# A change to a kernel

A Trainium2 kernel in Tile for eight cores. Each change is traced through the code before it is run; then its result is given, and at the end why.

## The inputs

From the reference program:

~~~python
D_MODEL = 1024
BATCH = 1
SEQ = 1024
DEPTH = 2
CTX_LEN = 256
GRID_W = 64
HGRN_HEADS = 8
HGRN_HEAD_DIM = D_MODEL // HGRN_HEADS
CHUNK = 64
CONV_WIDTH = 3
FFN_HIDDEN = ((8 * D_MODEL + 3 * 256 - 1) // (3 * 256)) * 256
N_HGRN_LAYERS = (DEPTH + 1) // 2
N_CONV_LAYERS = DEPTH // 2
N_MOD = 6
EPS = 1e-6
F_FLOOR = 1e-6
kernel_name = "hybrid_hgrn2_shortconv_dit_trunk"
_drawn_inputs = setup_float32
def setup_float32(seed: int = 0) -> dict:
    key = jax.random.key(0)
    ks = jax.random.split(key, 16)
    d = D_MODEL
    def nrm(k, shape, scale):
        return scale * jax.random.normal(k, shape, jnp.float32)
    return {
        "x": nrm(ks[0], (BATCH, SEQ, d), 1.0),
        "c": nrm(ks[1], (BATCH, d), 1.0),
        "ctx": nrm(ks[2], (BATCH, CTX_LEN, d), 1.0),
        "c_ctx": nrm(ks[3], (d,), 1.0),
        "ada_w": nrm(ks[4], (DEPTH, d, N_MOD * d), 0.5 * d ** -0.5),
        "ada_b": nrm(ks[5], (DEPTH, N_MOD * d), 0.01),
        "norm_w": 1.0 + nrm(ks[6], (DEPTH, 4, d), 0.05),
        "hgrn_w_in": nrm(ks[7], (N_HGRN_LAYERS, d, 5 * d), d ** -0.5),
        "hgrn_w_out": nrm(ks[8], (N_HGRN_LAYERS, d, d), d ** -0.5),
        "hgrn_gnorm": 1.0 + nrm(ks[9], (N_HGRN_LAYERS, HGRN_HEAD_DIM), 0.05),
        "hgrn_lb": 1.0 + nrm(ks[10], (N_HGRN_LAYERS, HGRN_HEADS * HGRN_HEAD_DIM), 0.5),
        "conv_w_in": nrm(ks[11], (N_CONV_LAYERS, d, 3 * d), d ** -0.5),
        "conv_w": nrm(ks[12], (N_CONV_LAYERS, CONV_WIDTH, d), CONV_WIDTH ** -0.5),
        "conv_w_out": nrm(ks[13], (N_CONV_LAYERS, d, d), d ** -0.5),
        "ffn_w_in": nrm(ks[14], (DEPTH, d, 2 * FFN_HIDDEN), d ** -0.5),
        "ffn_w_out": nrm(ks[15], (DEPTH, FFN_HIDDEN, d), FFN_HIDDEN ** -0.5),
    }
def setup_float32(seed=0):
    import zlib
    import numpy as np
    out = dict(_drawn_inputs(seed))
    spreads = {}
    factors = {'ctx': 37.297, 'c_ctx': 26.881, 'hgrn_gnorm': 8.731}
    for name, (base, spread) in spreads.items():
        noise = np.random.default_rng([zlib.crc32(name.encode()), seed]).standard_normal(out[name].shape)
        drawn = base * np.exp(spread * noise) if base else spread * noise
        out[name] = __import__('jax').numpy.asarray(drawn.astype(out[name].dtype))
    for name, factor in factors.items():
        out[name] = (out[name] * factor).astype(out[name].dtype)
    return out
def setup_inputs():
    return {k: jnp.asarray(v).astype(jnp.bfloat16) for k, v in setup_float32(0).items()}
~~~

## The kernel

This version passes the check below.

~~~python
import numpy as np
import ml_dtypes
import concourse.bass as bass
import concourse.tile as tile
from concourse import mybir
from concourse.masks import make_identity
from concourse.libnrt import PhysicalAddress, logical_to_physical_core_id, get_dma_mask_from_physical
A = mybir.AluOpType
AF = mybir.ActivationFunctionType
F32 = mybir.dt.float32
BF = mybir.dt.bfloat16
I32 = mybir.dt.int32
U8 = mybir.dt.uint8
ALL = [list(range(8))]
PSUM = bass.MemoryType.PSUM
EPS = 1e-6
def input_shard_spec():
    return {
        "ffn_w_out": (None, "hbm", None),
        "conv_w_out": (None, "hbm", None),
        "conv_w": (None, None, "hbm"),
    }
def kernel(tc, ins, outs):
    nc = tc.nc
    ii, tt = np.arange(128)[:, None] % 32, np.arange(256)[None, :] % 32
    mask_np = np.zeros((128, 5, 256), np.uint8)
    for l in range(5):
        b = 1 << l
        mask_np[:, l, :] = (ii // (2 * b) == tt // (2 * b)) & (ii // b != tt // b)
    dmask_np = (ii == tt).astype(ml_dtypes.bfloat16)
    mask_d = nc.inline_tensor(mask_np, "mask_c")
    dmask_d = nc.inline_tensor(dmask_np, "dmask_c")
    pid_a = nc.scalar.partition_id()
    V, ACT, PE, PL = nc.vector, nc.scalar, nc.tensor, nc.gpsimd
    pc = tc.alloc_tile_pool(name="pc", bufs=1)
    pH = tc.alloc_tile_pool(name="pH", bufs=1, side="right")
    pA = tc.alloc_tile_pool(name="pA", bufs=1, side="right")
    a2a = pc.tile([128, 8, 128], BF, name="a2a")
    G1 = pc.tile([128, 8, 2, 2], F32, name="G1")
    G2 = pc.tile([128, 8, 10], F32, name="G2")
    hcs = [[pc.tile([128, 2, 8, 64], BF, name=f"hc{s}{h}") for h in range(2)] for s in range(3)]
    yrs = [[[pc.tile([128, 4, 64], BF, name=f"yr{s}{h}{k}") for k in range(2)] for h in range(2)] for s in range(3)]
    hx = [pA.tile([128, 8, 2, 160], BF, name=f"hx{k}") for k in range(4)]
    wf = pc.tile([128, 8, 1024], BF, name="wf")
    barG = pc.tile([128, 8, 1], F32, name="barG")
    shared = [a2a[:], G1[:], G2[:], hx[0][:], hx[1][:], hx[2][:], hx[3][:]] + [t[:, 1] for p in hcs for t in p] + [t[:] for p in yrs for q in p for t in q] + [wf[:], barG[:]]
    ident = pc.tile([128, 128], BF, name="ident")
    make_identity(nc, ident[:])
    mask = pH.tile([128, 5, 256], U8, name="mask")
    dmask = pH.tile([128, 256], BF, name="dmask")
    epsb = pc.tile([128, 1], F32, name="epsb")
    V.memset(epsb[:], EPS)
    ones = pc.tile([128, 128], BF, name="ones")
    V.memset(ones[:], 1.0)
    with tc.collective(replica_groups=ALL, shared_outs=shared, sems=14) as cc:
        semi = iter(range(14))
        p2s = cc.sems[0:6]
        p2i = iter(range(99))
        def p2p(*pairs):
            ss = [p2s[next(p2i) % 6] for _ in pairs]
            for arm in tc.SwitchCoreId([mybir.EngineType.Pool], n=128):
                me = arm.pa
                peer = PhysicalAddress(me.node_id, me.rid, me.pnc ^ 1)
                m = get_dma_mask_from_physical(me.phys, peer.phys)
                for (dst, src), s in zip(pairs, ss):
                    cc.remote_dma(dst, src, remote_sem=s, pid=peer.pnc, routing_id=peer.rid, dma_engine_mask=m)
            for (dst, src), s in zip(pairs, ss):
                cc.wait_inc(s, 16, acquire=[dst])
        OUTK = ([slice(0, 512), slice(512, 1024)], [slice(0, 256), slice(256, 640), slice(640, 1024)])
        def to_first(dst, src, hp, src_h):
            fks = OUTK[src_h]
            ss = [cc.sems[next(semi)] for _ in fks]
            for arm in tc.SwitchCoreId([mybir.EngineType.Pool], n=256):
                base = arm.logical - arm.logical % 8
                nd = arm.pa.node_id
                first = logical_to_physical_core_id(base, nd)
                pa = PhysicalAddress.from_phys(first)
                masks = [get_dma_mask_from_physical(logical_to_physical_core_id(base + r, nd), first) for r in range(1, 8)]
                r = arm.logical % 8
                for fk, s in zip(fks, ss):
                    if r == 0:
                        cc.wait_inc(s, sum(bin(m).count("1") for m in masks), acquire=[dst[hp, 1:8, fk]])
                    else:
                        cc.remote_dma(dst[hp, r, fk], src[hp, fk], remote_sem=s, pid=pa.pnc, routing_id=pa.rid,
                                      dma_engine_mask=masks[r - 1])
        def newton(pool, ss, shape, n, tag, out=None):
            m = pool.tile(shape, F32, name=tag + "m", tag=tag + "m")
            V.tensor_scalar(m[:], ss, 1.0 / n, EPS, A.mult, A.add)
            t = pool.tile(shape, F32, name=tag + "t", tag=tag + "t")
            y = pool.tile(shape, F32, name=tag + "y", tag=tag + "y")
            V.tensor_scalar(y[:].bitcast(I32), m[:].bitcast(I32), -0.5, 0x5f3759df, A.mult, A.add)
            for it in range(2):
                V.scalar_tensor_tensor(t[:], y[:], -0.5, y[:], A.mult, A.mult)
                V.tensor_tensor(t[:], t[:], m[:], A.mult)
                V.scalar_tensor_tensor(y[:] if it == 0 or out is None else out, t[:], 1.5, y[:], A.add, A.mult)
            return y
        ps = tc.alloc_tile_pool(name="ps1", bufs=1, space=PSUM)
        def mmt():
            return ps.tile([128, 512], F32, name="mm", tag="mm", bufs=3)
        def sct(n=64):
            return ps.tile([128, 8, n], F32, name="sc", tag="sc", bufs=2)
        def tpt():
            return ps.tile([128, 1024], BF, name="tp", tag="tp", bufs=3)
        DEPTH = 3
        issued = []
        def raw(i):
            return getattr(i, "ins", i)
        hold = []
        ET = mybir.EngineType
        ms = tc.manual_schedule(engines={ET.PE, ET.Activation, ET.DVE, ET.Pool})
        ms.__enter__()
        def dma(out, in_, depth=DEPTH):
            i = nc.sync.dma_start(out, in_)
            i = getattr(i, "ins", i)
            while hold:
                tc.add_manual_dep(i, hold.pop().name, mybir.DependencyInfo(
                    mybir.DependencyClass.Sync, mybir.DependencyReason.DATA), reason="after the gather is ready")
            if len(issued) >= depth:
                tc.add_manual_dep(i, issued[-depth].name, mybir.DependencyInfo(
                    mybir.DependencyClass.Sync, mybir.DependencyReason.DATA), reason="pace")
            issued.append(i)
        pdma = nc.gpsimd.dma_start
        sdma = nc.sync.dma_start
        cr = pA.tile([16, 128], BF, name="cr")
        sdma(cr[0:8, :], ins["c"][0].rearrange("(j p) -> j p", p=128))
        sdma(cr[8:16, :], ins["c_ctx"][:].rearrange("(j p) -> j p", p=128))
        pid = nc.sync.partition_id()
        par = pid % 2
        ada0 = pA.tile([128, 8, 256], BF, name="ada0", tag="adc", bufs=3)
        adaw = [ins["ada_w"][l].rearrange("(j p) f -> p j f", p=128) for l in range(2)]
        sdma(ada0[:], adaw[0][:, :, bass.ds(pid * 256, 256)])
        xown = pH.tile([128, 1024], BF, name="xown")
        cown = pA.tile([32, 1024], BF, name="cown")
        nc.scalar.dma_start(xown[:], ins["x"][0, bass.ds(pid_a * 128, 128), :])
        nc.scalar.dma_start(cown[:], ins["ctx"][0, bass.ds(pid_a * 32, 32), :])
        nwr = pA.tile([64, 128], BF, name="nwr")
        pdma(nwr[:], ins["norm_w"].rearrange("l n (j p) -> (l n j) p", p=128))
        abr = pA.tile([96, 128], BF, name="abr")
        pdma(abr[:], ins["ada_b"].rearrange("l (j p) -> (l j) p", p=128))
        W = [pA.tile([128, 8, 128], BF, name=f"W{t}") for t in range(5)]
        win = ins["hgrn_w_in"][0].rearrange("(j p) f -> p j f", p=128)
        def wload(t):
            dma(W[t][:], win[:, :, bass.ds(t * 1024 + pid * 128, 128)])
        wload(2)
        cvr = pA.tile([13, 128], BF, name="cvr")
        pdma(cvr[0:12, :], ins["conv_w"][0].rearrange("w (j p) -> (w j) p", p=128))
        pdma(cvr[12:13, :], ins["hgrn_gnorm"][:, :])
        pdma(mask[:], mask_d[:, :, :])
        pdma(dmask[:], dmask_d[:, :])
        def fin_load(l, j0, pool, tag, n=4, depth=DEPTH):
            t = pool.tile([128, n, 2, 1408], BF, name=f"fi{l}{j0}", tag=tag)
            w = ins["ffn_w_in"][l].rearrange("(j p) f -> p j f", p=128)
            for j in range(n):
                for g in range(2):
                    dma(t[:, j, g, :], w[:, j0 + j, bass.ds(par * 1408 + g * 2816, 1408)], depth)
            return [t[:, j] for j in range(n)]
        def ffn_out_load(l, pool, tag, ks=range(0, 11, 2), t=None):
            if t is None:
                t = pool.tile([128, 11, 1024], BF, name=f"fo{l}", tag=tag)
            w = ins["ffn_w_out"][l].rearrange("(j p) f -> p j f", p=128)
            for k in ks:
                dma(t[:, k:min(11, k + 2), :], w[:, k:min(11, k + 2), :])
            return t
        tp = tpt()
        PE.transpose(tp[:, 0:16], cr[:, :], ident[0:16, 0:16])
        csig = pA.tile([128, 16], F32, name="csig")
        ACT.activation(csig[:], tp[:, 0:16], AF.Sigmoid)
        scT = pA.tile([128, 2, 8], BF, name="scT")
        V.tensor_tensor(scT[:].rearrange("p a b -> p (a b)"), tp[:, 0:16], csig[:], A.mult)
        ssx = pA.tile([128, 2], F32, name="ssx")
        V.memset(ssx[:], 1.0)
        xn = pA.tile([128, 1024], BF, name="xn")
        cn = pA.tile([32, 1024], BF, name="cn")
        rx = pA.tile([128, 128], BF, name="rx")
        rc = pA.tile([32, 32], BF, name="rc")
        ACT.activation(xn[:], xown[:], AF.Square, accum_out=ssx[:, 0:1])
        V.scalar_tensor_tensor(cn[:], cown[:], 1.0, cown[:], A.mult, A.mult, accum_out=ssx[0:32, 1:2])
        mp = mmt()
        for blk in range(2):
            for j in range(8):
                PE.matmul(mp[:, blk * 2:blk * 2 + 2], ada0[:, j, blk * 128:(blk + 1) * 128], scT[:, :, j],
                          start=(j == 0), stop=(j == 7))
        m1 = pA.tile([128, 2, 2], F32, name="m1")
        hold.append(raw(ACT.activation(m1[:].rearrange("p a b -> p (a b)"), mp[:, 0:4], AF.Copy)))
        wload(0)
        s = cc.sems[next(semi)]
        inc = cc.remote_dma_broadcast_einops(G1[:], m1[:], remote_sem=s, repeat="R p a b -> S p R a b")
        cc.wait_inc(s, inc, acquire=[G1[:]])
        r = newton(pA, ssx[:], [128, 2], 1024.0, "nx")
        V.tensor_scalar(rx[:], ident[:], r[:, 0:1], None, A.mult)
        V.tensor_scalar(rc[:], ident[0:32, 0:32], r[0:32, 1:2], None, A.mult)
        tp = tpt()
        PE.transpose(tp[:, 0:64], nwr[:, :], ident[0:64, 0:64])
        PE.transpose(tp[:, 64:160], abr[:, :], ident[0:96, 0:96])
        PE.transpose(tp[:, 160:173], cvr[:, :], ident[0:13, 0:13])
        txs = [mmt(), mmt()]
        tcs = [tpt()[:].bitcast(F32) for _ in range(2)]
        for k in range(2):
            for j in range(4 * k, 4 * k + 4):
                PE.matmul(txs[k][:, (j % 4) * 128:(j % 4) * 128 + 128], xown[:, j * 128:(j + 1) * 128], rx[:], start=True, stop=True)
            for j in range(4 * k, 4 * k + 4):
                PE.matmul(tcs[k][:, (j % 4) * 32:(j % 4) * 32 + 32], cown[:, j * 128:(j + 1) * 128], rc[:], start=True, stop=True)
        wt = sct()[:].rearrange("p a b -> p (a b)")
        for _ in range(7):
            PE.matmul(wt, ident[:], xown[:, 0:512], start=True, stop=True)
        cst = pc.tile([128, 173], F32, name="cst")
        ACT.activation(cst[:], tp[:, 0:173], AF.Copy)
        cst2 = cst[:, 160:173]
        nw = cst[:, 0:64].rearrange("p (l n j) -> p l n j", l=2, n=4)
        ab = cst[:, 64:160]
        mod1 = pH.tile([128, 2, 16], F32, name="mod1")
        aS = pH.tile([128, 2, 8], F32, name="aS")
        for c in range(2):
            V.tensor_tensor(mod1[:, c, :], G1[:].rearrange("p r a b -> p (r a) b")[:, :, c], ab[:, 0:16], A.add)
        for c in range(2):
            V.scalar_tensor_tensor(aS[:, c, :], mod1[:, c, 8:16], 1.0, nw[:, 0, 0, :], A.add, A.mult)
        ho = [pA.tile([128, 2, 160], BF, name=f"ho{k}") for k in range(4)]
        for k in range(4):
            for j2 in range(2):
                j = 2 * k + j2
                last = V.tensor_scalar(ho[k][:, j2, 32:160], txs[k // 2][:, (j % 4) * 128:(j % 4 + 1) * 128], aS[:, 0, j:j + 1],
                                       mod1[:, 0, j:j + 1], A.mult, A.add)
                ACT.activation(ho[k][:, j2, 0:32], tcs[k // 2][:, (j % 4) * 32:(j % 4 + 1) * 32], AF.Identity,
                               bias=mod1[:, 1, j:j + 1], scale=aS[:, 1, j:j + 1])
            s = cc.sems[next(semi)]
            inc = cc.remote_dma_broadcast_einops(hx[k][:], ho[k][:], remote_sem=s, repeat="R p a b -> S p R a b")
            cc.wait_inc(s, inc, acquire=[hx[k][:]])
        hold.append(getattr(last, "ins", last))
        dg = [[None] * 4 for _ in range(3)]
        for w_ in range(3):
            for i in range(4):
                t = pc.tile([128, 128], BF, name=f"dg{w_}{i}")
                V.tensor_scalar(t[:], ident[:], cst2[:, w_ * 4 + i:w_ * 4 + i + 1], None, A.mult)
                dg[w_][i] = t
        us = []
        for k in range(2):
            u = pc.tile([128, 2, 66], BF, name=f"u{k}")
            PL.memset(u[:], 0.0)
            us.append(u)
        wload(3)
        wload(1)
        adc = []
        def adc_load(q):
            t = pA.tile([128, 8, 256], BF, name=f"adc{q}", tag="adc", bufs=3)
            if q < 2:
                dma(t[:], adaw[0][:, :, bass.ds(pid * 512 + 2048 + 256 * q, 256)])
            else:
                dma(t[:], adaw[1][:, :, bass.ds(pid * 768 + 256 * (q - 2), 256)])
            adc.append(t)
        adc_load(0)
        adc_load(1)
        wload(4)
        adc_load(2)
        wout = wf
        wo_d = ins["hgrn_w_out"][0].rearrange("(j p) f -> p j f", p=128)
        f0in = fin_load(0, 0, pc, "fA0")
        F = [pH.tile([128, 1280], F32, name=f"F{d}") for d in range(2)]
        K = [pH.tile([128, 1280], BF, name=f"K{d}") for d in range(2)]
        Q = [pH.tile([128, 1024], BF, name=f"Q{d}") for d in range(2)]
        q0 = pH.tile([128, 1024], BF, name="q0")
        vt = pH.tile([128, 10, 128], BF, name="vt")
        gs = pH.tile([128, 8, 128], BF, name="gs")
        hcx = pA.tile([128, 8, 256], BF, name="hcx")
        for k in range(4):
            PL.tensor_copy(hcx[:, 2 * k:2 * k + 2, :].rearrange("p j (r t) -> p j r t", r=8),
                           hx[k][:, :, :, 0:32].rearrange("p r j t -> p j r t"))
        def tok(j, n):
            return hcx[:, j, :] if n == 0 else hx[j // 2][:, 4 * n - 4:4 * n, j % 2, 32:160]
        def tchunk(j, i):
            return hcx[:, j, i * 128:(i + 1) * 128] if i < 2 else hx[j // 2][:, i - 2, j % 2, 32:160]
        def proj_mm(p, t, n, j0, j1):
            for j in range(j0, j1):
                PE.matmul(p[:, 0:256] if n == 0 else p[:], W[t][:, j, :], tok(j, n), start=(j == 0), stop=(j == 7))
        cols = [(0, 256), (256, 768), (768, 1280)]
        def gate_evac(p, d, n):
            lo, hi = cols[n]
            ACT.activation(F[d][:, lo:hi], p[:, 0:hi - lo], AF.Sigmoid)
            ACT.activation(K[d][:, lo:hi], p[:, 0:hi - lo], AF.Sigmoid, scale=-1.0)
            if n == 0:
                V.tensor_scalar(F[d][:, lo:hi], F[d][:, lo:hi], 1e-6, None, A.max)
        def qmul(d, n):
            f = F[d][:, 256 + 512 * n:768 + 512 * n]
            V.scalar_tensor_tensor(Q[d][:, 512 * n:512 * n + 512], f, 1e-6, q0[:, 512 * n:512 * n + 512], A.max, A.mult)
            V.tensor_scalar(f, f, 1e-6, None, A.max)
        P = pH.tile([128, 8, 128], BF, name="P")
        Pc = pH.tile([128, 256], BF, name="Pc")
        Pd = pH.tile([128, 256], BF, name="Pd")
        T = [F[d][:, 256:] for d in range(2)]
        RC = [pH.tile([128, 256], F32, name=f"RC{d}") for d in range(2)]
        one1 = pH.tile([128, 1], F32, name="one1")
        V.memset(one1[:], 1.0)
        KTc = [pH.tile([128, 2, 128], BF, name=f"KTc{d}") for d in range(2)]
        KTx = [F[d][:, 256:768].bitcast(BF).rearrange("p (a b) -> p a b", a=8) for d in range(2)]
        S0 = [pH.tile([128, 128], BF, name=f"S0{d}") for d in range(2)]
        def blocks(lhs, rhs, view=None):
            t = sct(32)
            for c in range(8):
                for q in range(4):
                    o = c * 128 + q * 32
                    ov, rv = t[q * 32:(q + 1) * 32, c, :], rhs[:, o:o + 32]
                    if view is not None:
                        ov, rv = view(ov), view(rv)
                    PE.matmul(ov, lhs[:, 256 + o:256 + o + 32], rv, start=True, stop=True)
            return t[:].rearrange("p a b -> p (a b)")
        def diag(d):
            t = blocks(K[d], q0)
            if d == 0:
                ACT.activation(Pc[:], t, AF.Copy)
            else:
                V.tensor_tensor(Pd[:], t, dmask[:], A.mult)
        def level(d, l):
            b = 1 << l
            def vw(a, k=1 - d):
                return a.rearrange("p (n two b) -> p n two b", two=2, b=b)[:, :, k, :]
            if l < 5:
                t = blocks(K[d], Q[d], vw)
            elif l == 5:
                t = sct(32)
                for c in range(8):
                    for q in (d, d + 2):
                        o = c * 128 + q * 32
                        o2 = c * 128 + (q ^ 1) * 32
                        PE.matmul(t[q * 32:(q + 1) * 32, c, :], K[d][:, 256 + o:256 + o + 32], Q[d][:, o2:o2 + 32],
                                  start=True, stop=True)
            else:
                t = sct(64)
                for c in range(8):
                    o, o2 = c * 128 + d * 64, c * 128 + (1 - d) * 64
                    PE.matmul(t[d * 64:(d + 1) * 64, c, :], K[d][:, 256 + o:256 + o + 64], Q[d][:, o2:o2 + 64],
                              start=True, stop=True)
            n = 1024 // (2 * b)
            tv = T[d].rearrange("p (n two) -> p n two", two=2)
            qv, kv = vw(Q[d][:]), vw(K[d][:, 256:], d)
            if l < 6:
                V.tensor_tensor(qv, qv, tv[:, :, d:d + 1].to_broadcast([128, n, b]), A.mult)
            PL.tensor_tensor(kv, kv, tv[:, :, 1 - d:2 - d].to_broadcast([128, n, b]), A.mult)
            tn = pH.tile([128, n], F32, name=f"T{l}{d}", tag=f"T{l % 2}{d}")
            V.tensor_tensor(tn[:], tv[:, :, 0], tv[:, :, 1], A.mult)
            T[d] = tn[:]
            if l < 5:
                V.copy_predicated(vw(Pc[:]), vw(mask[:, l, :]), vw(t))
            elif l == 5:
                for q in (d, d + 2):
                    ACT.activation(P[q * 32:(q + 1) * 32, :, (q ^ 1) * 32:(q ^ 1) * 32 + 32],
                                   t[q * 32:(q + 1) * 32, :, :], AF.Copy)
            else:
                ACT.activation(P[d * 64:(d + 1) * 64, :, (1 - d) * 64:(1 - d) * 64 + 64], t[d * 64:(d + 1) * 64, :, :], AF.Copy)
                qlast[d] = (qv, tv)
        qlast = [None, None]
        def q_last(d):
            qv, tv = qlast[d]
            PL.tensor_tensor(qv, qv, tv[:, :, d:d + 1].to_broadcast([128, 8, 64]), A.mult)
        def ctx_scan(d):
            if d == 0:
                V.tensor_tensor_scan(RC[0][:, ::-1], F[0][:, 255::-1], one1[:].to_broadcast([128, 256]), 1.0, A.mult, A.mult)
                PL.tensor_tensor(K[0][:, 0:255], K[0][:, 0:255], RC[0][:, 1:256], A.mult)
            else:
                V.tensor_tensor_scan(RC[1][:], F[1][:, 0:256], one1[:].to_broadcast([128, 256]), 1.0, A.mult, A.mult)
                PL.tensor_tensor(K[1][:, 1:256], K[1][:, 1:256], RC[1][:, 0:255], A.mult)
        def ctx_turn(d):
            tp = tpt()
            for i in range(2):
                PE.transpose(tp[:, i * 128:(i + 1) * 128], K[d][:, i * 128:(i + 1) * 128], ident[:])
            ACT.activation(KTc[d][:].rearrange("p a b -> p (a b)"), tp[:, 0:256], AF.Copy)
        def ctx_state(d):
            p = mmt()
            for i in range(2):
                PE.matmul(p[:, 0:128], KTc[d][:, i, :], vt[:, i, :], start=(i == 0), stop=(i == 1))
            ACT.activation(S0[d][:], p[:, 0:128], AF.Copy)
        m2 = pH.tile([128, 10], F32, name="m2")
        xres = pc.tile([128, 8, 128], F32, name="xres")
        def fill_v(i0):
            n = min(4, 10 - i0)
            p = mmt()
            for i in range(n):
                for j in range(8):
                    PE.matmul(p[:, i * 128:(i + 1) * 128], tchunk(j, i0 + i), W[1][:, j, :],
                              start=(j == 0), stop=(j == 7))
                if i == n - 1:
                    ACT.activation(vt[:, i0:i0 + n, :].rearrange("p a b -> p (a b)"), p[:, 0:n * 128], AF.Copy)
                yield
        def fill_g(i0):
            p = tpt()[:].bitcast(F32)
            for i in range(4):
                for j in range(8):
                    PE.matmul(p[:, i * 128:(i + 1) * 128], tchunk(j, 2 + i0 + i), W[4][:, j, :],
                              start=(j == 0), stop=(j == 7))
                if i == 3:
                    ACT.activation(gs[:, i0:i0 + 4, :].rearrange("p a b -> p (a b)"), p, AF.Silu)
                yield
        def fill_m(q):
            p = tpt()[:].bitcast(F32)
            for i in range(2):
                for j in range(8):
                    PE.matmul(p[:, i:i + 1], adc[q][:, j, i * 128:i * 128 + 128], scT[:, 0, j:j + 1],
                              start=(j == 0), stop=(j == 7))
            ACT.activation(m2[:, 2 * q:2 * q + 2], p[:, 0:2], AF.Copy)
            if q < 2:
                adc_load(q + 3)
            if q == 1:
                f0in.extend(fin_load(0, 4, pc, "fA1"))
                for k in range(4):
                    dma(wout[:, 2 * k:2 * k + 2, :], wo_d[:, 2 * k:2 * k + 2, :])
            yield
        def fill_x():
            tp = tpt()
            for j in range(8):
                PE.transpose(tp[:, j * 128:(j + 1) * 128], xown[:, j * 128:(j + 1) * 128], ident[:])
            ACT.activation(xres[:].rearrange("p a b -> p (a b)"), tp[:], AF.Copy)
            yield
        def fillers():
            yield from fill_m(0)
            yield from fill_m(1)
            yield from fill_v(0)
            yield from fill_v(4)
            yield from fill_v(8)
            yield from fill_g(0)
            yield from fill_g(4)
            yield from fill_m(2)
            yield from fill_m(3)
            yield from fill_m(4)
        fillg = fillers()
        def fill(n):
            for _ in range(n):
                next(fillg, None)
        pz = [mmt() for _ in range(3)]
        pq = [sct()[:].rearrange("p a b -> p (a b)") for _ in range(2)]
        for j in range(0, 6, 2):
            for n in (1, 2):
                proj_mm(pz[n], 2, n, j, j + 2)
            for n in range(2):
                proj_mm(pq[n], 0, n + 1, j, j + 2)
        proj_mm(pz[1], 2, 1, 6, 8)
        gate_evac(pz[1], 0, 1)
        proj_mm(pq[0], 0, 1, 6, 8)
        ACT.activation(q0[:, 0:512], pq[0], AF.Copy, scale=128.0 ** -0.5)
        qmul(0, 0)
        proj_mm(pz[2], 2, 2, 6, 8)
        gate_evac(pz[2], 0, 2)
        proj_mm(pq[1], 0, 2, 6, 8)
        ACT.activation(q0[:, 512:1024], pq[1], AF.Copy, scale=128.0 ** -0.5)
        qmul(0, 1)
        pb = mmt()
        proj_mm(pb, 3, 1, 0, 8)
        gate_evac(pb, 1, 1)
        diag(0)
        qmul(1, 0)
        pb = mmt()
        proj_mm(pb, 3, 2, 0, 8)
        gate_evac(pb, 1, 2)
        level(0, 0)
        qmul(1, 1)
        proj_mm(pz[0], 2, 0, 0, 8)
        gate_evac(pz[0], 0, 0)
        level(0, 1)
        diag(1)
        pb = mmt()
        proj_mm(pb, 3, 0, 0, 8)
        gate_evac(pb, 1, 0)
        dump = pH.tile([128, 1], F32, name="dump")
        ACT.activation(dump[:], epsb[:], AF.Silu)
        level(0, 2)
        fill(2)
        level(1, 0)
        fill(2)
        level(0, 3)
        fill(2)
        level(1, 1)
        fill(2)
        ctx_scan(0)
        level(0, 4)
        fill(2)
        level(1, 2)
        fill(2)
        level(0, 5)
        fill(2)
        level(1, 3)
        fill(1)
        level(1, 4)
        level(0, 6)
        fill(2)
        V.tensor_tensor(Pc[:], Pc[:], Pd[:], A.add)
        Pcv = Pc[:].rearrange("p (a b) -> p a b", a=8)
        dS = [{}, {}]
        def k_transposed(d):
            fl = KTx[d].rearrange("p a b -> p (a b)")
            for k in range(2):
                hs = slice(512 * k, 512 * k + 512)
                tp = tpt()
                for i in range(4 * k, 4 * k + 4):
                    o = (i - 4 * k) * 128
                    PE.transpose(tp[:, o:o + 128], K[d][:, 256 + i * 128:256 + (i + 1) * 128], ident[:])
                ACT.activation(fl[:, hs], tp[:, 0:512], AF.Copy)
        def state_in(d):
            orders = list(range(7)) if d == 0 else list(range(7, 0, -1))
            two = [mmt(), mmt()] if d == 0 else [sct()[:].rearrange("p a b -> p (a b)") for _ in range(2)]
            for k, c in enumerate(orders):
                o = two[k // 4][:, (k % 4) * 128:(k % 4) * 128 + 128]
                PE.matmul(o, KTx[d][:, c, :], vt[:, c + 2, :], start=True, stop=True)
                dS[d][c] = o
        SS = [[S0[0]], [S0[1]]]
        def s_step(d, k):
            if k < 7:
                c = k if d == 0 else 7 - k
                Sn = pH.tile([128, 128], BF, name=f"S{d}{k}", tag=f"S{d}", bufs=8)
                V.scalar_tensor_tensor(Sn[:], SS[d][k][:], T[d][:, c:c + 1], dS[d][c], A.mult, A.add)
                SS[d].append(Sn)
        def p_diag(q):
            ACT.activation(P[q * 32:(q + 1) * 32, :, q * 32:(q + 1) * 32], Pcv[q * 32:(q + 1) * 32], AF.Copy)
        level(1, 5)
        p_diag(0)
        p_diag(1)
        k_transposed(0)
        fill(1)
        level(1, 6)
        ctx_scan(1)
        ctx_turn(0)
        fill(1)
        ctx_state(0)
        state_in(0)
        ctx_turn(1)
        for k in range(3):
            s_step(0, k)
        k_transposed(1)
        ctx_state(1)
        q_last(0)
        q_last(1)
        for k in range(3, 5):
            s_step(0, k)
        p_diag(2)
        p_diag(3)
        fill(2)
        ACT.activation(dump[:], epsb[:], AF.Sqrt)
        state_in(1)
        fill(4)
        for k in range(7):
            if k < 2:
                s_step(0, 5 + k)
            s_step(1, k)
        fill(20)
        s = cc.sems[next(semi)]
        inc = cc.remote_dma_broadcast_einops(G2[:], m2[:], remote_sem=s, repeat="R p a -> S p R a")
        cc.wait_inc(s, inc, acquire=[G2[:]])
        pA.release()
        pB = tc.alloc_tile_pool(name="pB", bufs=1, reuse_waits="tile")
        f0out = ffn_out_load(0, pB, "f0out", range(0, 4, 2))
        gn = cst2[:, 12:13]
        sso = pH.tile([128, 8], F32, name="sso")
        srt = pH.tile([128, 8], F32, name="srt")
        ro = pH.tile([128, 8], F32, name="ro")
        junk3 = pH.tile([128, 128], BF, name="junk3")
        og = q0[:].rearrange("p (a b) -> p a b", a=8)
        ogT = P
        fl = ogT[:].rearrange("p a b -> p (a b)")
        def dummy(n):
            for _ in range(n):
                PE.matmul(warm, ident[:], vt[:, 0:4, :], start=True, stop=True)
        pairs = (6, 4, 2, 0)
        warm = sct()[:].rearrange("p a b -> p (a b)")
        ops = [(mmt()[:] if i < 3 else sct()[:].rearrange("p a b -> p (a b)")) for i in range(4)]
        def pair_o(pi, c0):
            for c in (c0 + 1, c0):
                o = ops[pi][:, (c % 2) * 128:(c % 2) * 128 + 128]
                PE.matmul(o, P[:, c, :], vt[:, c + 2, :], start=True, stop=False)
                PE.matmul(o, Q[0][:, c * 128:(c + 1) * 128], SS[0][c][:], start=False, stop=False)
                PE.matmul(o, Q[1][:, c * 128:(c + 1) * 128], SS[1][7 - c][:], start=False, stop=True)
        def pair_a(pi, c0):
            p2 = slice(c0, c0 + 2)
            for c in range(c0, c0 + 2):
                ACT.activation(junk3[:], ops[pi][:, (c % 2) * 128:(c % 2) * 128 + 128], AF.Square, accum_out=sso[:, c:c + 1])
            ACT.activation(srt[:, p2], sso[:, p2], AF.Sqrt, bias=epsb[:], scale=1.0 / 128.0)
            V.tensor_tensor(og[:, p2, :], ops[pi][:, 0:256].rearrange("p (a b) -> p a b", a=2), gs[:, p2, :], A.mult)
        def pair_b(pi, c0):
            p2 = slice(c0, c0 + 2)
            V.reciprocal(ro[:, p2], srt[:, p2])
            tpo = tpt()
            for c in range(c0, c0 + 2):
                V.tensor_scalar(og[:, c, :], og[:, c, :], ro[:, c:c + 1], None, A.mult)
                PE.transpose(tpo[:, (c % 2) * 128:(c % 2) * 128 + 128], og[:, c, :], ident[:])
            tps[pi] = tpo
        tps = [None] * 4
        def pair_c(pi, c0):
            fo = fl[:, c0 * 128:c0 * 128 + 256]
            if pi == 3:
                V.tensor_scalar(fo, tps[pi][:, 0:256], gn, None, A.mult)
            else:
                ACT.activation(fo, tps[pi][:, 0:256], AF.Copy, scale=gn)
        for pi, c0 in enumerate(pairs):
            pair_o(pi, c0)
        dummy(3)
        for pi, c0 in enumerate(pairs):
            pair_a(pi, c0)
            if pi:
                pair_b(pi - 1, c0 + 2)
                dummy(1)
        pair_c(0, 6)
        pair_b(3, 0)
        for pi in range(1, 4):
            pair_c(pi, pairs[pi])
        for _ in fill_x():
            pass
        dummy(5)
        s = cc.sems[next(semi)]
        inc = cc.remote_dma_broadcast_einops(a2a[:], ogT[:], remote_sem=s, rearrange="R p S f -> S p R f")
        cc.wait_inc(s, inc, acquire=[a2a[:]])
        ms.__exit__(None, None, None)
        mL0 = pc.tile([128, 4, 8], F32, name="mL0")
        mL1 = pc.tile([128, 6, 8], F32, name="mL1")
        V.tensor_tensor(mL0[:].rearrange("p a b -> p (a b)").rearrange("p (r k) -> p r k", r=8), G2[:, :, 0:4],
                        ab[:, 16:48].rearrange("p (r k) -> p r k", r=8), A.add)
        V.tensor_tensor(mL1[:].rearrange("p a b -> p (a b)").rearrange("p (r k) -> p r k", r=8), G2[:, :, 4:10],
                        ab[:, 48:96].rearrange("p (r k) -> p r k", r=8), A.add)
        seq = []
        spec = [(mL0[:, 0], nw[:, 0, 1], nw[:, 0, 2], mL0[:, 2], mL0[:, 1]),
                (mL0[:, 3], nw[:, 0, 3], nw[:, 1, 0], mL1[:, 1], mL1[:, 0]),
                (mL1[:, 2], nw[:, 1, 1], nw[:, 1, 2], mL1[:, 4], mL1[:, 3]),
                (mL1[:, 5], nw[:, 1, 3], None, None, None)]
        for k, (g, n1, n2, sc, sh) in enumerate(spec):
            gw = pc.tile([128, 8], F32, name=f"gw{k}")
            V.tensor_tensor(gw[:], g, n1, A.mult)
            av = None
            if n2 is not None:
                av = pc.tile([128, 8], F32, name=f"av{k}")
                V.scalar_tensor_tensor(av[:], sc, 1.0, n2, A.add, A.mult)
            seq.append((gw, av, sh))
        ps.release()
        pH.release()
        pD = tc.alloc_tile_pool(name="pD", bufs=1, side="right", reuse_waits="tile")
        ps = tc.alloc_tile_pool(name="ps2", bufs=1, space=PSUM)
        cwin = pD.tile([128, 8, 3, 512], BF, name="cwin")
        cwo = pD.tile([128, 4, 1024], BF, name="cwo", tag="cwo")
        def conv_load():
            cw = ins["conv_w_in"][0].rearrange("(j p) f -> p j f", p=128)
            for g in range(3):
                for q in range(4):
                    dma(cwin[:, 2 * q:2 * q + 2, g, :], cw[:, 2 * q:2 * q + 2, bass.ds(g * 1024 + par * 512, 512)])
            cwo_d = ins["conv_w_out"][0].rearrange("(j p) f -> p j f", p=128)
            for q in range(4):
                dma(cwo[:, q, :], cwo_d[:, q, :])
        xf = pD.tile([128, 1024], BF, name="xf")
        shx = []
        for k in range(3):
            t = pD.tile([128, 8, 64], BF, name=f"shx{k}")
            PL.tensor_copy(t[:], seq[k][2].unsqueeze(2).to_broadcast([128, 8, 64]))
            shx.append(t)
        def ypt():
            return [ps.tile([128, 4, 2, 64], F32, name="y", tag="y", bufs=4) for _ in range(2)]
        def act_t(name, dt=F32):
            return pD.tile([128, 8, 64], dt, name=name, tag=name, bufs=2)
        def bc(v):
            return v.unsqueeze(2).to_broadcast([128, 8, 64])
        def bc4(v, k):
            return v[:, 4 * k:4 * k + 4].unsqueeze(2).to_broadcast([128, 4, 64])
        def rms_tail(sq, tag, sqrt, res):
            st = ps.tile([128, 64], F32, name="st", tag="st", bufs=1)
            for j in range(8):
                PE.matmul(st[:], ones[:], sq[:, j, :], start=(j == 0), stop=(j == 7))
            r = pD.tile([128, 64], BF, name=tag + "r", tag=tag + "r")
            m = pD.tile([128, 64], F32, name=tag + "m", tag=tag + "m")
            if sqrt:
                ACT.activation(m[:], st[:], AF.Sqrt, bias=epsb[:], scale=1.0 / 1024.0)
                with nc.allow_low_precision(reason="the factor multiplies bf16 values"):
                    V.reciprocal(r[:], m[:])
                yield
            else:
                yield
                V.tensor_scalar(m[:], st[:], 1.0 / 1024.0, EPS, A.mult, A.add)
                t = pD.tile([128, 64], F32, name=tag + "t", tag=tag + "t")
                y = pD.tile([128, 64], F32, name=tag + "y", tag=tag + "y")
                V.tensor_scalar(y[:].bitcast(I32), m[:].bitcast(I32), -0.5, 0x5f3759df, A.mult, A.add)
                for it in range(2):
                    V.scalar_tensor_tensor(t[:], y[:], -0.5, y[:], A.mult, A.mult)
                    V.tensor_tensor(t[:], t[:], m[:], A.mult)
                    V.scalar_tensor_tensor(y[:] if it == 0 else r[:], t[:], 1.5, y[:], A.add, A.mult)
                    yield
            res.append(r[:].unsqueeze(1).to_broadcast([128, 4, 64]))
        def chain(h, stage, yp, sqrt=(False, False)):
            gw, av, sh = seq[stage]
            xr = [xres[:, 4 * k:4 * k + 4, h * 64:(h + 1) * 64] for k in range(2)]
            yg = act_t("yg", BF)
            ygk = [yg[:, 4 * k:4 * k + 4] for k in range(2)]
            ysum = act_t("ysum") if stage else None
            sq = act_t("sq", BF)
            res = []
            if stage == 3:
                xrT = pD.tile([128, 1024], F32, name="xrT", tag="cwo")
                hp = slice(h * 64, h * 64 + 64)
                xb = act_t("xa", BF)
                V.tensor_copy(xb[:], xres[:, :, hp])
                yield
                for k in range(2):
                    tp = ps.tile([128, 512], BF, name="tpx", tag="y", bufs=4)
                    for j in range(4):
                        PE.transpose(tp[hp, j * 128:(j + 1) * 128], xb[:, 4 * k + j, :], ident[:])
                    ACT.activation(xrT[hp, 512 * k:512 * k + 512], tp[hp, :], AF.Copy)
                yield
            for k in range(2):
                if stage:
                    ys = ysum[:, 4 * k:4 * k + 4]
                    V.tensor_tensor(ys, (yp[0] if len(yp) == 1 else yp)[k][:, :, 0, :], yrs[stage - 1][h][k][:], A.add)
                else:
                    ys = yp[k][:, :, 0, :]
                ACT.activation(sq[:, 4 * k:4 * k + 4], ys, AF.Square)
                V.tensor_tensor(ygk[k], ys, bc4(gw, k), A.mult)
                yield
            if stage == 3:
                yield from final(h, yg, sq, xrT, sqrt[0])
                return
            yield from rms_tail(sq, f"na{h}", sqrt[0], res)
            sq = act_t("sq", BF)
            for k in range(2):
                V.tensor_tensor(ygk[k], ygk[k], res[0], A.mult)
                V.tensor_tensor(xr[k], xr[k], ygk[k], A.add)
                ACT.activation(sq[:, 4 * k:4 * k + 4], xr[k], AF.Square)
            t = act_t("xa", BF)
            tk = [t[:, 4 * k:4 * k + 4] for k in range(2)]
            for k in range(2):
                V.tensor_tensor(tk[k], xr[k], bc4(av, k), A.mult)
            yield
            yield from rms_tail(sq, f"nb{h}", sqrt[1], res)
            hc = hcs[stage][h]
            for k in range(2):
                V.tensor_tensor(tk[k], tk[k], res[1], A.mult)
            for k in range(2):
                lastop[0] = V.tensor_tensor(hc[:, 0, 4 * k:4 * k + 4], tk[k], shx[stage][:, 4 * k:4 * k + 4], A.add)
            p2p((hc[:, 1], hc[:, 0]))
        def final(h, yg, sq, xrT, sqrt):
            hp = slice(h * 64, h * 64 + 64)
            ov = outs[0][0].rearrange("(r h p) f -> h p r f", h=2, p=64)[h]
            st = ps.tile([128, 64], F32, name="st", tag="st", bufs=1)[hp, 0:1]
            tps = [ps.tile([128, 512], BF, name="tpf", tag="y", bufs=4) for _ in range(2)]
            def turn(k):
                for j in range(4):
                    PE.transpose(tps[k][hp, j * 128:(j + 1) * 128], yg[:, 4 * k + j, :], ident[:])
            turn(0)
            for j in range(8):
                PE.matmul(st, sq[:, j, :], ones[:, 0:1], start=(j == 0), stop=(j == 7))
            turn(1)
            m, t, y = [pD.tile([128, 1], F32, name=f"fin{i}{h}")[hp, :] for i in range(3)]
            if sqrt:
                ACT.activation(m, st, AF.Sqrt, bias=epsb[hp, :], scale=1.0 / 1024.0)
                V.reciprocal(y, m)
            else:
                yield
                V.tensor_scalar(m, st, 1.0 / 1024.0, EPS, A.mult, A.add)
                V.tensor_scalar(y.bitcast(I32), m.bitcast(I32), -0.5, 0x5f3759df, A.mult, A.add)
                for it in range(2):
                    V.scalar_tensor_tensor(t, y, -0.5, y, A.mult, A.mult)
                    V.tensor_tensor(t, t, m, A.mult)
                    V.scalar_tensor_tensor(y, t, 1.5, y, A.add, A.mult)
                yield
            yr = pD.tile([128, 512], BF, name="yrt", tag="yrt")
            cuts = [(0, 512), (512, 1024)] if h == 0 else [(0, 256), (256, 512), (512, 640), (640, 1024)]
            for lo, hi in cuts:
                if lo >= 512:
                    ACT.activation(yr[hp, lo - 512:hi - 512], tps[1][hp, lo - 512:hi - 512], AF.Copy, scale=y)
            for lo, hi in cuts:
                if lo < 512:
                    V.scalar_tensor_tensor(xf[hp, lo:hi], tps[0][hp, lo:hi], y, xrT[hp, lo:hi], A.mult, A.add)
                else:
                    V.tensor_tensor(xf[hp, lo:hi], yr[hp, lo - 512:hi - 512], xrT[hp, lo:hi], A.add)
            to_first(wf, xf, hp, h)
            nc.sync.dma_start(ov[:, 0, :], xf[hp])
            for fk in OUTK[h]:
                nc.sync.dma_start(ov[:, 1:8, fk], wf[hp, 1:8, fk])
        def outproj(h, stage, wo_t, at, passes, res):
            yp = ypt()
            pairs = []
            n = passes[-1][-1]
            for lo, hi in passes:
                for k in range(2):
                    for j in range(4):
                        jo = 4 * k + j
                        for i in range(lo, hi):
                            PE.matmul(yp[k][:, j].rearrange("p a b -> p (a b)"), wo_t[:, i, jo * 128:(jo + 1) * 128], at[:, i, :],
                                      start=(i == 0 and j == 0), stop=(i == n - 1 and j == 3))
                    if hi == n:
                        ys = pD.tile([128, 4, 64], BF, name="ys", tag="ys", bufs=4)
                        ACT.activation(ys[:], yp[k][:, :, 1, :], AF.Copy)
                        pairs.append((yrs[stage][h][k][:], ys[:]))
                    if k or n == 11:
                        yield
            p2p(*pairs)
            res.append(yp)
        def ffn(h, stage, win_t, at):
            hc = hcs[stage][h]
            for i in range(11):
                p = ps.tile([128, 2, 128], F32, name="f1", tag="f1", bufs=3)
                for g in range(2):
                    for j in range(8):
                        PE.matmul(p[:, g, :].rearrange("p (a b) -> p a b", a=2), win_t[j][:, g, i * 128:(i + 1) * 128],
                                  hc[:, :, j, :], start=(j == 0), stop=(j == 7))
                sg = pD.tile([128, 128], BF, name="sg", tag="sg", bufs=2)
                sl = ACT.activation(sg[:], p[:, 0, :], AF.Silu)
                if stage == 0 and h == 0 and i == 1:
                    hold.append(raw(sl))
                    conv_load()
                    f1in.extend(fin_load(1, 0, pB, "f1in0"))
                    f1in.extend(fin_load(1, 4, pD, "f1in1", 2))
                V.tensor_tensor(at[:, i, :], sg[:], p[:, 1, :], A.mult)
                yield
        f1in, f1out = [], []
        lastop = [None]
        def taps(i, pend, at):
            p, cb, u = pend
            for w_ in range(3):
                PE.matmul(p[:, 3], dg[w_][i][:], u[:, :, w_:w_ + 64], start=(w_ == 0), stop=(w_ == 2))
            V.tensor_tensor(at[:, i, :].rearrange("p (a b) -> p a b", a=2), cb[:], p[:, 3], A.mult)
        def conv(h, stage, at, yp_res):
            hc = hcs[stage][h]
            pend = None
            for i in range(4):
                p = ps.tile([128, 4, 2, 64], F32, name="f1", tag="f1", bufs=3)
                for g in (1, 2, 0):
                    for j in range(8):
                        PE.matmul(p[:, g], cwin[:, j, g, i * 128:(i + 1) * 128],
                                  hc[:, :, j, :], start=(j == 0), stop=(j == 7))
                    if g == 0 and pend is not None:
                        taps(i - 1, pend, at)
                    if g:
                        yield
                cs = pD.tile([128, 2, 64], F32, name="cs", tag="cs", bufs=2)
                ACT.activation(cs[:], p[:, 1], AF.Copy)
                cb = pD.tile([128, 2, 64], F32, name="cb", tag="cb", bufs=2)
                ACT.activation(cb[:], p[:, 0], AF.Copy)
                u = us[i % 2]
                V.tensor_tensor(u[:, :, 1:65], cs[:], p[:, 2], A.mult)
                pend = (p, cb, u)
                yield
            o = outproj(h, stage, cwo, at, ((0, 2), (2, 3), (3, 4)), yp_res)
            next(o)
            yield
            taps(3, pend, at)
            next(o)
            yield
            for _ in o:
                yield
        yps = [ypt(), ypt()]
        def y_half(h):
            for jo in range(8):
                for e in range(8):
                    i = PE.matmul(yps[h][jo // 4][:, jo % 4, 0], wout[:, e, jo * 128:(jo + 1) * 128], a2a[:, e, h * 64:h * 64 + 64],
                                  start=(e == 0), stop=(e == 7))
                    if h == 0 and jo == 0 and e == 0:
                        hold.append(raw(i))
        def run(main, side, at, extra={}):
            for n, _ in enumerate(main):
                if n in extra:
                    extra[n]()
                for _ in range(at.count(n)):
                    next(side, None)
        def seqn(*gs):
            for g in gs:
                yield from g
        def flush(g):
            for _ in g:
                pass
        FP = ((0, 7), (7, 11))
        def at_tile():
            return pD.tile([128, 11, 128], BF, name="at", tag="at", bufs=2)
        dump2 = pD.tile([128, 1], F32, name="dump2")
        bar = pD.tile([128, 1], F32, name="bar")
        with tc.manual_schedule(engines={ET.DVE, ET.Activation, ET.PE, ET.Pool}):
            y_half(0)
            ffn_out_load(0, pB, "f0out", range(4, 11, 2), f0out)
            c0 = chain(0, 0, yps[0], sqrt=(True, True))
            for _ in range(3):
                next(c0)
            y_half(1)
            flush(c0)
            wt = ps.tile([128, 512], F32, name="f1", tag="f1", bufs=3)
            for _ in range(6):
                PE.matmul(wt[:], ident[:], wout[:, 0, 0:512], start=True, stop=True)
            ACT.activation(dump2[:], epsb[:], AF.Silu)
            ACT.activation(bar[:], yps[1][1][:, 3, 0, 63:64], AF.Copy)
            ats = [at_tile(), at_tile()]
            c1 = chain(1, 0, yps[1])
            r0 = []
            run(seqn(ffn(0, 0, f0in, ats[0]), outproj(0, 0, f0out, ats[0], FP, r0)), c1, [0, 0, 2, 3, 4, 5, 7, 8, 9, 10])
            flush(c1)
            s = cc.sems[next(semi)]
            inc = cc.remote_dma_broadcast_einops(barG[:], bar[:], remote_sem=s, repeat="R p a -> S p R a")
            bar_wait = (s, inc)
            r1 = []
            c0 = chain(0, 1, r0[0], sqrt=(False, True))
            load_rest = lambda: f1in.extend(fin_load(1, 6, pc, "fA0", 2))
            def to_sqrt():
                ACT.activation(dump2[:], epsb[:], AF.Sqrt)
            run(seqn(ffn(1, 0, f0in, ats[1]), outproj(1, 0, f0out, ats[1], FP, r1)), c0, [2, 2, 4, 5, 6, 7, 10, 10],
                {10: lambda: (to_sqrt(), load_rest())})
            flush(c0)
            cc.wait_inc(bar_wait[0], bar_wait[1], acquire=[barG[:], wf[:]], block_collective=True)
            c1 = chain(1, 1, r1[0], sqrt=(True, True))
            r0 = []
            run(conv(0, 1, at_tile(), r0), c1, [2, 4, 6, 6, 10, 11])
            flush(c1)
            c0 = chain(0, 2, r0[0], sqrt=(True, True))
            r1 = []
            run(conv(1, 1, at_tile(), r1), c0, [2, 4, 6, 6, 10, 11])
            flush(c0)
            hold.append(raw(lastop[0]))
            f1out.append(ffn_out_load(1, pc, "fA1"))
            ACT.activation(dump2[:], epsb[:], AF.Silu)
            c1 = chain(1, 2, r1[0])
            ats = [at_tile(), at_tile()]
            r0 = []
            run(seqn(ffn(0, 2, f1in, ats[0]), outproj(0, 2, f1out[0], ats[0], FP, r0)), c1, [2, 2, 4, 5, 6, 7, 9, 10, 11, 12])
            flush(c1)
            r1 = []
            c0 = chain(0, 3, r0[0])
            c1 = chain(1, 3, r1, sqrt=(True, True))
            run(seqn(ffn(1, 2, f1in, ats[1]), outproj(1, 2, f1out[0], ats[1], FP, r1)), c0, [0, 1, 2, 3, 5, 6, 7, 7],
                {10: to_sqrt, 11: lambda: next(c1), 12: lambda: next(c1)})
            flush(c0)
            flush(c1)
        ps.release()
        pD.release()
        pB.release()
    pc.release()
~~~

## The check

Each version is built for the chip and then run in the instruction-level simulator with its race detector on. The run must end, and the outputs must be finite and agree with the reference within bounds. A version can fail by a data race, a semaphore race, a deadlock, NaN or inf, wrong values, a read of memory that it has not written, or a refusal by the build. The simulator fills memory that was never written with NaN and refuses most reads of bytes that still belong to an earlier tile. Tile gives a tile its slot at its first write; tiles of one tag take their slots in the order in which the code first writes them, while other ready work may be reordered; a deadlock over slots is found when the kernel is built. The race detector takes semaphore waits and drains, with what follows from them, as order. Queue order serves between TensorE's matmuls and transposes, except in the row-tile case below; on another engine it does not order a compute instruction's write after an earlier compute instruction's read, whatever the distance. It also counts as data races, when nothing orders them, two engines on one PSUM bank and 32-partition quadrant, reads included; two matmuls from different row tiles of one tiling mode into one bank and quadrant; and two Pool instructions in which different Q7 cores both read or both write the same 16 partitions, the cores being counted from each operand's start partition. A wait on an engine's compute instruction covers its earlier compute instructions. Most reads of SBUF or PSUM bytes last written under another tensor's name are refused, padding included.

## Change 1, to the kernel above

~~~diff
--- before.py
+++ after.py
@@ -52,8 +52,8 @@
     V.memset(epsb[:], EPS)
     ones = pc.tile([128, 128], BF, name="ones")
     V.memset(ones[:], 1.0)
-    with tc.collective(replica_groups=ALL, shared_outs=shared, sems=14) as cc:
-        semi = iter(range(14))
+    with tc.collective(replica_groups=ALL, shared_outs=shared, sems=12) as cc:
+        semi = iter(range(12))
         p2s = cc.sems[0:6]
         p2i = iter(range(99))
         def p2p(*pairs):
@@ -69,7 +69,7 @@
         OUTK = ([slice(0, 512), slice(512, 1024)], [slice(0, 256), slice(256, 640), slice(640, 1024)])
         def to_first(dst, src, hp, src_h):
             fks = OUTK[src_h]
-            ss = [cc.sems[next(semi)] for _ in fks]
+            ss = [cc.sems[next(semi)] for _ in fks] if src_h else [cc.sems[6], cc.sems[next(semi)]]
             for arm in tc.SwitchCoreId([mybir.EngineType.Pool], n=256):
                 base = arm.logical - arm.logical % 8
                 nd = arm.pa.node_id
@@ -694,14 +694,16 @@
                         PE.transpose(tp[hp, j * 128:(j + 1) * 128], xb[:, 4 * k + j, :], ident[:])
                     ACT.activation(xrT[hp, 512 * k:512 * k + 512], tp[hp, :], AF.Copy)
                 yield
-            for k in range(2):
+            for k, (ja, jb) in enumerate(P3 if last_of(h, stage - 1) else P2):
+                nj = jb - ja
                 if stage:
-                    ys = ysum[:, 4 * k:4 * k + 4]
-                    V.tensor_tensor(ys, (yp[0] if len(yp) == 1 else yp)[k][:, :, 0, :], yrs[stage - 1][h][k][:], A.add)
+                    ys = ysum[:, ja:jb]
+                    V.tensor_tensor(ys, (yp[0] if len(yp) == 1 else yp)[k][:, 0:nj, 0, :],
+                                    yrs[stage - 1][h][ja // 4][:, ja % 4:ja % 4 + nj], A.add)
                 else:
                     ys = yp[k][:, :, 0, :]
-                ACT.activation(sq[:, 4 * k:4 * k + 4], ys, AF.Square)
-                V.tensor_tensor(ygk[k], ys, bc4(gw, k), A.mult)
+                ACT.activation(sq[:, ja:jb], ys, AF.Square)
+                V.tensor_tensor(yg[:, ja:jb], ys, gw[:, ja:jb].unsqueeze(2).to_broadcast([128, nj, 64]), A.mult)
                 yield
             if stage == 3:
                 yield from final(h, yg, sq, xrT, sqrt[0])
@@ -763,22 +765,26 @@
             nc.sync.dma_start(ov[:, 0, :], xf[hp])
             for fk in OUTK[h]:
                 nc.sync.dma_start(ov[:, 1:8, fk], wf[hp, 1:8, fk])
+        def last_of(h, stage):
+            return h == 1 and stage == 2
+        P2 = ((0, 4), (4, 8))
+        P3 = ((0, 4), (4, 6), (6, 8))
         def outproj(h, stage, wo_t, at, passes, res):
-            yp = ypt()
+            yp = ypt() + ([ps.tile([128, 4, 2, 64], F32, name="y", tag="y", bufs=4)] if last_of(h, stage) else [])
             pairs = []
             n = passes[-1][-1]
             for lo, hi in passes:
-                for k in range(2):
-                    for j in range(4):
-                        jo = 4 * k + j
+                for k, (ja, jb) in enumerate(P3 if last_of(h, stage) else P2):
+                    for jo in range(ja, jb):
+                        j = jo - ja
                         for i in range(lo, hi):
                             PE.matmul(yp[k][:, j].rearrange("p a b -> p (a b)"), wo_t[:, i, jo * 128:(jo + 1) * 128], at[:, i, :],
-                                      start=(i == 0 and j == 0), stop=(i == n - 1 and j == 3))
+                                      start=(i == 0 and j == 0), stop=(i == n - 1 and jo == jb - 1))
                     if hi == n:
-                        ys = pD.tile([128, 4, 64], BF, name="ys", tag="ys", bufs=4)
-                        ACT.activation(ys[:], yp[k][:, :, 1, :], AF.Copy)
-                        pairs.append((yrs[stage][h][k][:], ys[:]))
-                    if k or n == 11:
+                        ys = pD.tile([128, 4, 64], BF, name="ys", tag="ys", bufs=5)
+                        ACT.activation(ys[:, 0:jb - ja], yp[k][:, 0:jb - ja, 1, :], AF.Copy)
+                        pairs.append((yrs[stage][h][ja // 4][:, ja % 4:ja % 4 + jb - ja], ys[:, 0:jb - ja]))
+                    if k == 1 or k == 0 and n == 11:
                         yield
             p2p(*pairs)
             res.append(yp)
~~~

### Trace

1. Hunks in order.
 - `sems=14` becomes 12, and `semi` ranges over 12.
 - `to_first` with `src_h == 0` takes `[cc.sems[6], cc.sems[next(semi)]]` instead of two fresh semaphores.
 - `chain`: the first loop runs over `P3` or `P2` segments `(ja, jb)`, touching `ysum`, `sq`, `yg`, `yrs`, `yp`.
 - `outproj`: for h=1, stage 2 there is a third PSUM tile of tag "y" (bufs=4), split 4/2/2. Tag "ys" gets bufs=5. Three p2p pairs replace two, and the yield condition is rewritten.

2. Semaphore supply. `next(semi)` runs for G1 (0), four `hx` (1–4), G2 (5), a2a (6) and bar (7). Then `to_first` h=0 takes one (8) and h=1 takes three (9, 10, 11). That is 12 draws from `iter(range(12))`. The old code drew 13 of 14. `to_first(…, 0)` is emitted at n=7 of the `ffn(1, 2)` run, before the h=1 call, and the bar broadcast was much earlier. The supply is exact.

3. Can `sems[6]`, the a2a semaphore, be met by the wrong increments? On core 0 its first use ends with `cc.wait_inc(s, inc, acquire=[a2a[:]])`. The new increments come from cores 1–7 in `to_first`. Core 0 sends `bar` only after `ACT.activation(bar[:], yps[1][1][:, 3, 0, 63:64], AF.Copy)`, which reads the last group of `y_half(1)`, whose matmuls read `a2a` after that wait. Each core r passes `cc.wait_inc(bar_wait[0], bar_wait[1], acquire=[barG[:], wf[:]], ...)`, which needs all bar broadcasts, before its later `to_first`. Core 0's a2a wait therefore precedes any new increment of its semaphore 6. The other cores never wait on their own semaphore 6 again. Reuse after a broadcast with a different increment already exists: `p2s = cc.sems[0:6]` are the G1, hx and G2 semaphores. The bar wait closes the reuse of `sems[6]`.

4. p2p rotation, by index modulo 6: hc00 0, hc10 1, out00 2–3, hc01 4, out10 5–6, hc11 7, out01 8–9, hc02 10, out11 11–12, hc12 13, out02 14–15, out12 now 16, 17, 18. Nothing later calls `p2p`, since stage 3 goes to `final`. Index 18 reuses semaphore 0, last used at 12. Can the peer's 18 arrive before the local wait for 12 is done? The peer issues 18 after its wait for 13. This core sends 13 (hc12) only after its own wait for 12: chain(1, 2) at stage 2 reads `yrs[1][1]`, which that wait acquires. This is closed by data dependence. The three semaphores within the call, 4, 5 and 0, are distinct.

5. `outproj` flags. For `P2`, k=1: jo 4..7, j 0..3, stop at jo==7, the same as j==3 before. For `P3`: k=1 covers jo 4, 5 and k=2 covers jo 6, 7, each with j 0, 1. `start=(i == 0 and j == 0)` fires once per tile. Each tile is [128,4,2,64] F32 = 2048 B, one bank, so no start clears another group. Pass (0,7) starts, and pass (7,11) continues with start false. j=1 at i=0 finds its bits clear and overwrites, as the Trainium skill states for PSUM flags. Values hold.

6. Yields. `k == 1 or k == 0 and n == 11` yields for k=0 and 1 with n=11, and only for k=1 with n=4; k=2 never yields. The main trip numbering is unchanged: ffn n=0..10, pass 1 n=11 and 12, pass 2 n=13 and 14.

7. Tag "y" slots: four banks, plus st 1 and f1 3, make 8. Does a third `yp` deadlock? First-write order is: out02's two tiles, tpx twice (n=1), tpf twice (n=5), yp0 (before n=11), yp1 (before n=12), tpx0 and tpx1 of `chain(1, 3)` (n=12), yp2 (pass 1, k=2), then tpf0 and tpf1.
 - When yp2 is first written, yp0 and yp1 are open and tpx0/tpx1 hold the other two slots. yp2 waits for `ACT.activation(xrT[hp, ...], tp[hp, :], AF.Copy)`, which is emitted at n=12 and needs the transposes already ahead on PE and the xb copy from n=11.
 - tpx0 and tpx1 in turn wait for chain(0, 3)'s tpf readers, emitted at n=7 and depending on nothing later.
 - tpf0 of h=1 takes the other tpx slot. tpf1 takes a `yp` slot whose readers (ys copy, ysum add) are emitted before `final`.
 Every wait points backward in code order, so there is no cycle.

8. The ys copies. Two-column tiles write `ys[:, 0:2]` and send exactly `ys[:, 0:jb - ja]`. Destinations are `yrs[2][1][1][:, 0:2]` and `[:, 2:4]`, and `acquire=[dst]` names the same slices. `ja % 4` gives 0, 0, 2 and `ja // 4` gives 0, 1, 1. All eight columns arrive, and no unwritten byte is sent. With bufs=5, tiles 10, 11, 12 reuse the slots of 5, 6, 7, sent at least one whole outproj earlier.

9. The `chain` loop. For h=1, stage 3, `last_of(1, 2)` is true. `yp` is `r1`, length 1, so `yp[0]` is the list of three, and `[k][:, 0:nj, 0, :]` has nj 4, 2, 2, matching the `yrs` slices. For h=0, stage 3, `yp` is a list of two, used with `P2`. At stage 0, `last_of(h, -1)` is false. `yg`, `sq` and `ysum` are covered 0:4, 4:6, 6:8 before `final` reads `yg` and `sq`. The third yield is absorbed by `flush(c1)`. `r1` is filled before the third `next`, since only two are called during the run. Each add still has a single PSUM input.

10. SBUF at the second phase, in bytes, padded to 32.
 - pc: a2a 2048, G1 128, G2 320, hcs 12288, yrs 6144, wf 16384, barG 32, ident 256, epsb 32, ones 256, cst 704, dg 3072, u 576, fA0 and fA1 45056, xres 4096, mL 320, gw/av 224. Sum 91936.
 - pB: 45056.
 - pD: cwin 24576, cwo 8192, xf 2048, shx 3072, yg/ysum/sq/xa 10240, rms tails 3072 (nb0 always takes the sqrt path, so has no t or y), fin 192, yrt 1024, ys 2560, f1in1 11264, sg 512, at 5632, cs and cb 2048, dump2 and bar 64. Sum 74496.
 - Total 211488. The Trainium skill gives about 208 KiB usable. The added 512 B leaves about 1,300 B.

11. Bank sharing. The ACT ys copy and the DVE ysum add read the same `yp` bank. Both go through one tile, so they are serialised. The new third tile has its own bank.

12. Weighing. No step leaves a fault. The riskiest access is the remote increment on `sems[6]`; the bar wait before `to_first` closes it. Next is the slot of yp2, closed by the earlier-emitted xrT copies, then the SBUF margin of about 1.3 KB. The version is forecast to pass.

Verdict before the run: it passes the check (chance of passing: 86 in 100).

### Result

The version passed the check.

## Why change 1 passed

A near version failed with a semaphore race:

~~~text
concourse.bass_interp.WorkerRaceCondition: Worker process crashed during simulation: 1 (exit code 1)
Worker 1 raised bass_rust.SemaphoreRace: core 2 (I-5615) increments semaphore 108:collective_7_88 from 32 to 48 and is ordered neither after Pool's earlier waits for it nor after every update those waits counted: on hardware it may be what one of them saw instead.
~~~

From that version to this one (the hunks that bear on the fault; 4 others are left out):

~~~diff
--- before.py
+++ after.py
@@ -71,5 +70,5 @@
         def to_first(dst, src, hp, src_h):
             fks = OUTK[src_h]
-            ss = [cc.sems[next(semi)] for _ in fks] if src_h else cc.sems[6:8]
+            ss = [cc.sems[next(semi)] for _ in fks] if src_h else [cc.sems[6], cc.sems[next(semi)]]
             for arm in tc.SwitchCoreId([mybir.EngineType.Pool], n=256):
                 base = arm.logical - arm.logical % 8
~~~

The riskiest reuse is `cc.sems[6]`, which already counted the a2a broadcast. It holds because core 0 sends `bar` only after `ACT.activation(bar[:], yps[1][1][:, 3, 0, 63:64], AF.Copy)`. That copy follows the matmuls that read `a2a`, so core 0's a2a count is already met. Every other core's `to_first` is held by `cc.wait_inc(bar_wait[0], bar_wait[1], acquire=[barG[:], wf[:]], block_collective=True)`, which counts core 0's bar.

The near version had `cc.sems[6:8]`, so its second slice added on core 0 to index 7, the slot that the `bar` broadcast drew (`collective_7_88` in the message). Core 2's DMA lifts it from 32 to 48. Core 2's bar wait proves that all bars reached core 2. It does not prove that they reached core 0, or that core 0's Pool wait has passed. That matches "ordered neither after Pool's earlier waits for it nor after every update those waits counted". This version takes `cc.sems[next(semi)]` there, an index nobody waited on before (index 8).

The rule comes from the message: a remote increment needs order after earlier waits or after every update they counted. A later barrier gives that order when it counts something each waiter sent after its earlier wait was met and holds the new senders; the barrier's own semaphore does not have it.

On a chip. No chip run of this version is shown, and a pass in the simulator leaves that open.

The trace in hindsight. The forecast was right, for the right reason. Step 3 decided it: the `bar` copy depends on `a2a`, and the bar wait precedes `to_first`. One sentence there is false: "The other cores never wait on their own semaphore 6 again". The output DMA after the join reads `wf[hp, 1:8, fk]`, so on every core it waits for the largest count over the arms, to which the join pads. The conclusion stands. Recounts agree on 12 draws, p2p index 18 on semaphore 0, 211488 B used with about 1,300 B left, eight PSUM banks. The pass settles the doubts over the reuse at 18 and the third "y" tile for the simulator. Step 3 does not say why index 7 would fail.

To carry over. When a collective semaphore is reused for remote increments, check that a later barrier, counting something each waiter sent after its earlier wait was met, holds the new senders, or that the new increments are ordered after every increment the earlier wait counted. Here the barrier's own semaphore meets neither test.
